# A change to a kernel

A Trainium2 kernel in Tile. Each change is traced through the code before it is run; then its result is given, and at the end why.

## The inputs

From the reference program:

~~~python
D_MODEL = 1024
BATCH = 1
SEQ = 512
DEPTH = 2
HEAD_DIM = 64
N_DIFF_HEADS = 6
DIFF_QK_DIM = HEAD_DIM // 2
N_GQA_HEADS = 6
N_GQA_KV_HEADS = 2
GQA_GROUP = N_GQA_HEADS // N_GQA_KV_HEADS
N_MEM_HEADS = 4
N_MEM = 256
GRID_W = 64
Q_BLOCK = 128
ROPE_THETA = 10000.0
NORM_EPS = 1e-6
DIFF_W = N_DIFF_HEADS * HEAD_DIM
GQA_W = N_GQA_HEADS * HEAD_DIM
GQA_KV_W = N_GQA_KV_HEADS * HEAD_DIM
MEM_W = N_MEM_HEADS * HEAD_DIM
D_MIX = DIFF_W + GQA_W + MEM_W
IN_SIZES = [DIFF_W, DIFF_W, DIFF_W, DIFF_W, GQA_W, GQA_KV_W, GQA_KV_W, GQA_W, MEM_W, MEM_W]
D_IN = sum(IN_SIZES)
IN_OFFSETS = [int(v) for v in np.cumsum(IN_SIZES)[:-1]]
N_MIXERS = 4
D_FF = 2816
EPS = 1e-6
S5_GROUP = 16
S5_GROUPS = D_MODEL // S5_GROUP
S5_STATE = 64
DT_MIN = 1e-3
DT_MAX = 1e-1
CONV_W = 31
GM_CHUNK = 128
GM_E = 2 * D_MODEL
GM_HEADS = 8
AT_HEADS = D_MODEL // HEAD_DIM
PATTERNS = ((128, 1), (512, 4), (2048, 16))
N_PATTERNS = len(PATTERNS)
BLOCK = 128
NUM_BUCKETS = 32
MAX_DISTANCE = 2048
def setup_inputs(seed=0):
    out = dict(first_inputs(seed))
    for name, value in second_inputs(seed + 1).items():
        if name != "x":
            out[name + "_2"] = value
    return out
def setup_inputs(seed=0):
    import zlib
    import numpy as np
    out = dict(_drawn_inputs(seed))
    spreads = {}
    factors = {'gqa_q_norm': 8.0,
     'gqa_k_norm': 8.0,
     'mem_norm': 8.0,
     's5_a_re_2': 200.0,
     's5_b_glu_2': 24.809,
     'cv_b_in_2': 8.0,
     'cv_dw_b_2': 6.848,
     'cv_ln_b_2': 8.0,
     'cv_b_out_2': 7.793,
     'diff_lambda': 4.411,
     'diff_subln': 8.0,
     's5_a_im_2': 38.928,
     's5_log_dt_2': 41.472,
     's5_b_re_2': 54.216,
     's5_b_im_2': 53.84,
     's5_c_re_2': 53.992,
     's5_c_im_2': 53.744}
    for name, (base, spread) in spreads.items():
        noise = np.random.default_rng([zlib.crc32(name.encode()), seed]).standard_normal(out[name].shape)
        drawn = base * np.exp(spread * noise) if base else spread * noise
        out[name] = __import__('jax').numpy.asarray(drawn.astype(out[name].dtype))
    for name, factor in factors.items():
        out[name] = (out[name] * factor).astype(out[name].dtype)
    return out
~~~

## The kernel

This version passes the check below. Parts that the changes do not touch are left out, as marked.

~~~python
import math
from contextlib import ExitStack
import concourse.bass as bass
import concourse.tile as tile
from concourse import mybir
from concourse.masks import make_identity
F32 = mybir.dt.float32
F32R = mybir.dt.float32r
I32 = mybir.dt.int32
AF = mybir.ActivationFunctionType
ALU = mybir.AluOpType
AX = mybir.AxisListType
P = 128
D = 1024
# ... lines 15 to 20 stand in the diff
    for l in range(2):
        for i in range(3):
            ent.append((("D", l, i), 8, 384))
        for i in range(2):
# ... lines 25 to 32 stand in the diff
        for s in range(2):
            if s == 1:
                if i == 0:
                    ent += [(("SI", h), 8, 512) for h in range(2)]
                    ent += [(("SG", h), 8, 256) for h in range(4)]
                    ent += [(("SO", h), 8, 512) for h in range(2)]
                else:
                    ent += [(("CI", f), 8, 256) for f in range(8)]
                    ent += [(("CO", h), 8, 512) for h in range(2)]
            for f in range(NF):
                ent.append((("U", i, s, f), 8, 256))
            for h in range(2):
                ent.append((("DN", i, s, h), NF, 512))
    plan, off = {}, 0
    for key, kt, n in ent:
# ... lines 48 to 54 left out
class Kern:
    def __init__(self, ctx, tc, aps):
        self.tc, self.nc, self.a = tc, tc.nc, aps
        nc = self.nc
        self.pool = ctx.enter_context(tc.tile_pool(name="sb", bufs=1))
        self.psp = ctx.enter_context(tc.tile_pool(name="ps", bufs=1, space=bass.MemoryType.PSUM))
        self.dram = ctx.enter_context(tc.tile_pool(name="dr", bufs=1, space=bass.MemoryType.DRAM))
# ... lines 62 to 74 stand in the diff
    def sb(self, shape, dt, tag, bufs):
        return self.pool.tile(shape, dt, tag=tag, bufs=bufs, name=self.name())
    def u4(self, shape, dt=F32):
        return self.sb(shape, dt, "u4", 10)
    def u8(self, shape, dt=F32):
        return self.sb(shape, dt, "u8", 6)
    def s2(self, shape, dt=F32):
# ... lines 82 to 91 stand in the diff
    def act(self, k):
        return (self.act0 if k < 4 else self.act1)[:, k % 4]
    def load(self, key):
        nc = self.nc
        kt, n, off = PLAN[key]
        for k0, nk in _groups(kt, n):
            c = nk * n
            o = off + P * k0 * n
            raw = self.sb([P, 1024], F32, "raw", 2)
            nc.sync.dma_start(out=raw[:, :c], in_=self.a["W"][o:o + P * c].rearrange("(p n) -> p n", n=c))
            h = self.sb([P, 1024], F32R, "w", 10)
            l = self.sb([P, 1024], F32R, "w", 10)
            nc.scalar.activation(h[:, :c], raw[:, :c], AF.Copy)
            nc.vector.tensor_tensor(out=l[:, :c], in0=raw[:, :c], in1=h[:, :c].bitcast(F32), op=ALU.subtract)
            for k in range(nk):
                yield h[:, k * n:(k + 1) * n], l[:, k * n:(k + 1) * n]
    def mm3(self, out, lhs, rhs, start, stop):
        mm = self.nc.tensor.matmul
        mm(out, lhs[0], rhs[0], start=start, stop=False)
        mm(out, lhs[0], rhs[1], start=False, stop=False)
        mm(out, lhs[1], rhs[0], start=False, stop=stop)
# ... lines 113 to 118 left out
    def atok(self, t):
        return [(self.act(k)[:, 0, t * P:(t + 1) * P], self.act(k)[:, 1, t * P:(t + 1) * P]) for k in range(8)]
# ... lines 121 to 137 left out
        nc.scalar.activation(xn, xt, AF.Square, accum_out=ss)
        r = self.rsq(ss, 1, D * EPS, 32.0)
        for hf in range(2):
# ... lines 141 to 143 left out
    def to_parts(self, src, dst):
        nc = self.nc
        tp = self.ps("tp", [P, 4, P])
        for i in range(4):
            nc.tensor.transpose(tp[:, i], src[:, i * P:(i + 1) * P], self.ident)
        self.splith(dst[:, :, 0], dst[:, :, 1], tp)
    def act_dest(self, t):
        def dest(k0):
            return (self.act0 if k0 == 0 else self.act1)[:, :, :, t * P:(t + 1) * P]
        return dest
    def chain(self, t, y0, ss0, ps1, gpost, mul, nxt, bias=None):
# ... lines 155 to 162 left out
        nc.scalar.activation(junk, src, AF.Square, accum_out=ss1)
# ... lines 164 to 172 left out
    def half0(self, ps, gpost, bias=None):
# ... lines 174 to 181 left out
        nc.scalar.activation(junk, src, AF.Square, accum_out=ss0)
# ... lines 183 to 188 left out
    def out_proj(self, key0, key1, lhs, gpost, mul, nxt, bias=None):
        ws = list(self.load(key0))
        ys = []
        for t in range(T):
            ps = self.pjav()
            for k in range(8):
                self.mm3(ps, lhs(k, t), ws[k], k == 0, k == 7)
            ys.append(self.half0(ps, gpost, bias))
        ws = list(self.load(key1))
        for t in range(T):
            ps = self.pjav()
            for k in range(8):
                self.mm3(ps, lhs(k, t), ws[k], k == 0, k == 7)
            self.chain(t, *ys[t], ps, gpost, mul, nxt, bias)
    def ffn(self, i, s, nxt, hook=None):
        nc = self.nc
        gts = []
        pair = None
        def gate(f, ps):
            nonlocal pair
            if f not in (4, 5) and f < 12:
                gt = self.u4([P, 2, 512], F32R)
            else:
                if f % 2 == 0:
                    pair = self.u8([P, 2, 2, 512], F32R)
# ... lines 214 to 234 stand in the diff
                    hook(0)
# ... lines 236 to 260 stand in the diff
            w = next(gen)
            for t in range(T):
                self.mm3(acc[t], lhs(k, t), w, k == 0, False)
        ws = list(gen)
        for t in range(T):
            for k in range(n1, NF):
                self.mm3(acc[t], lhs(k, t), ws[k - n1], False, k == NF - 1)
            self.chain(t, *ys[t], acc[t], gpost, 16.0, nxt)
    def attn(self, l, nxt):
        nc = self.nc
        v, g, act, mm = nc.vector, nc.gpsimd, nc.scalar, nc.tensor.matmul
        lam0 = 0.8 - 0.6 * math.exp(-0.3 * l)
        par = self.sb([P, 792], F32, "par", 1)
        rt = par[:, 0:512].rearrange("p (t e) -> p t e", t=T)
        nc.sync.dma_start(out=rt, in_=self.a["rope"])
        hg = par[:, 512:704]
        nc.sync.dma_start(out=hg, in_=self.a["hg"][l:l + 1, :].partition_broadcast(P))
# ... lines 278 to 283 stand in the diff
            gcs = self.u4([P, T, 2, 2, 64])
            for t in range(T):
                for cs in range(2):
                    for qk in range(2):
                        tb = rt[:, t, 64 + 32 * cs:96 + 32 * cs].rearrange("p (a f) -> p a f", a=2)
                        g.tensor_tensor(
                            out=gcs[:, t, cs, qk].rearrange("p (a h f) -> p a h f", a=2, h=2),
                            in0=tb.unsqueeze(2).to_broadcast([P, 2, 2, 16]),
                            in1=hg[:, 64 + 64 * qk:128 + 64 * qk].rearrange("p (a h f) -> p a h f", a=2, h=2),
                            op=ALU.mult)
            S["gcs"] = gcs
        def roped(ab, rq):
# ... lines 296 to 313 stand in the diff
            vS = self.u4([P, T, 2, P], F32R)
            S["D", ci] = qT, kT, vS
# ... lines 316 to 323 stand in the diff
                        o = 32 * cs + 16 * qk
                        v.tensor_tensor(
                            out=ab[:, cs, qk * P:qk * P + P].rearrange("p (g f) -> p g f", f=16),
                            in0=ps[:, qk * P:qk * P + P].rearrange("p (g f) -> p g f", f=16),
                            in1=rt[:, t, o:o + 16].unsqueeze(1).to_broadcast([P, 8, 16]), op=ALU.mult)
# ... lines 329 to 335 stand in the diff
                for qk in range(2):
                    s = rq[:, 4 * qk:4 * qk + 4]
                    if qk == 0:
                        w = st[:, 0:4].rearrange("p g (a c e) -> p g a c e", a=2, c=2)
                        h, lo = w[:, :, 0], w[:, :, 1]
                    else:
                        w = st[:, 4:8].rearrange("p g (c a e) -> p g c a e", a=2, c=2)
                        h, lo = w[:, :, :, 0], w[:, :, :, 1]
                    self.splith(h, lo, s.unsqueeze(2).to_broadcast([P, 4, 2, 32]))
# ... lines 345 to 353 stand in the diff
            vS = self.s2([P, T, P], F32R)
            S["G", ci] = qT, kT, vS
            gcs = S["gcs"]
# ... lines 357 to 364 stand in the diff
                act.activation(xn, ps[:, 0:256].rearrange("p (h e) -> p h e", h=4), AF.Copy)
                half_split(vS[:, t, 0:64], vS[:, t, 64:128], ps[:, 256:320])
                g.tensor_tensor(out=sq, in0=xn, in1=xn, op=ALU.mult)
# ... lines 368 to 374 stand in the diff
                ab = self.s2([P, 2, 4, 64])
                for cs in range(2):
                    v.tensor_tensor(out=ab[:, cs, 0:3], in0=xn[:, 0:3], in1=gcs[:, t, cs, 0].unsqueeze(1).to_broadcast([P, 3, 64]), op=ALU.mult)
# ... lines 378 to 384 stand in the diff
                            rq[:, 3].unsqueeze(1).to_broadcast([P, 2, 64]))
# ... lines 386 to 476 stand in the diff
            kind, ci, hd, t0 = u["id"]
            if kind != "D":
                return
            e, d, c = u["e"], u["d"], self.st(2)
# ... lines 481 to 483 left out
            g.tensor_copy(d1a[:, t0, 2 * ci + hd:2 * ci + hd + 1], d[:, 0:1])
        def unit_turn(u):
            kind, ci, hd, t0 = u["id"]
            e = u["e"]
            u["parts"] = []
            if kind == "M":
                for q in range(2):
                    tp = self.ps("tp", [P, 2, 2, P])
                    for i in range(2):
                        for kt in range(2):
                            nc.tensor.transpose(tp[:, i, kt], e[:, 2 * q + i, kt * P:(kt + 1) * P], self.ident)
# ... lines 495 to 497 left out
                    lo = ptl[:, ks, c].rearrange("p k (t c) -> p t k c", t=2)
# ... lines 499 to 501 left out
            for i in range(1 if kind == "D" else 2):
                c = slice((t0 + i) * P, (t0 + i + 1) * P)
                tp = self.ps("tp", [P, T, P])
# ... lines 505 to 511 left out
        def unit_av(u):
            kind, ci, hd, t0 = u["id"]
            if kind == "D" and t0 % 2 == 0:
                return
            vS = S["M"][2] if kind == "M" else S[kind, ci][2]
            head = kind, ci, hd
            if head not in S:
                S[head] = self.ps("av")
            acc = S[head]
            nk = 2 if kind == "M" else T
            for hf in ((0, 1) if kind == "M" else (t0 // 2,)):
                c = slice(hf * 256, hf * 256 + 256)
                for kt in range(nk):
                    vs = {"D": lambda: vS[:, kt, hd], "G": lambda: vS[:, kt], "M": lambda: vS[:, kt, hd]}[kind]()
                    kp = kt + 2 * (hd % 2) if kind == "M" else kt
                    mm(acc[:, c], vs, pth[:, kp, c], start=(kt == 0), stop=False)
                    mm(acc[:, c], vs, ptl[:, kp, c], start=False, stop=(kt == nk - 1))
            u["done"] = kind == "M" or t0 >= 2
        def unit_out(u):
            if not u.get("done"):
                return
            kind, ci, hd, t0 = u["id"]
            acc = S[kind, ci, hd]
            ot = self.s2([P, 512])
            act.activation(ot, acc, AF.Copy)
            o = self.ps("tp", [P, T, 64])
            for t in range(T):
                mm(o[:, t], ot[:, t * P:(t + 1) * P], self.fold, start=True, stop=True)
            mix = S["mix"]
            if kind != "D":
                col = 384 + (3 * ci + hd) * 64 if kind == "G" else 768 + hd * 64
# ... lines 543 to 549 stand in the diff
            act.activation(os[:, 0], o, AF.Copy)
            g.tensor_tensor(out=os[:, 1], in0=os[:, 0], in1=os[:, 0], op=ALU.mult)
            ss, q = self.st(T), self.st(T)
            g.tensor_tensor(out=q, in0=d1a[:, :, head], in1=d1a[:, :, head], op=ALU.mult)
            g.tensor_scalar(out=q, in0=q, scalar1=64 * EPS, scalar2=None, op0=ALU.mult)
            v.tensor_reduce(out=ss, in_=os[:, 1], axis=AX.X, op=ALU.add)
# ... lines 556 to 616 stand in the diff
        self.out_proj(("O", l, 0), ("O", l, 1), lambda k, t: self.atok(t)[k], gpost, 32.0, nxt)
    def round_(self, out, x, mul):
        m = 12582912.0
        self.nc.vector.tensor_scalar(out=out, in0=x, scalar1=mul, scalar2=m, op0=ALU.mult, op1=ALU.add)
# ... lines 621 to 623 left out
    def small(self, n):
        return self.sb([P, n], F32, f"sm{n}", 10)
    def exp_(self, out, x, n):
        nc = self.nc
        v = nc.vector
        y, k, p, a, b = (self.small(n) for _ in range(5))
# ... lines 630 to 641 left out
        for src, dst in ((a, i), (b, j)):
# ... lines 643 to 646 left out
    def sincos(self, cos, sin, y, n):
# ... lines 648 to 670 left out
        m, mm, od, ev = (self.small(n) for _ in range(4))
# ... lines 672 to 710 left out
    def s5_params(self):
# ... lines 712 to 720 left out
        dt, mag, t0 = self.small(32), self.small(32), self.small(32)
# ... lines 722 to 763 left out
        for hf in range(2):
# ... lines 765 to 774 left out
    def s5_batch(self, b):
# ... lines 776 to 789 left out
        for ri in range(2):
# ... lines 791 to 806 left out
        kp = self.ps("av", [P, 4, 32])
# ... lines 808 to 810 left out
        wv = self.u8([P, 4, 512])
        for ri in range(2):
            tp = self.ps("tp", [P, 4, P])
# ... lines 814 to 819 left out
        m2 = self.u4([P, 2, 2, 4, 64])
# ... lines 821 to 839 left out
    def s5(self, nxt):
# ... lines 841 to 844 left out
        def w_in(ch):
            ws = list(self.load(("SI", ch)))
            for t in range(T):
                ps = self.ps("pj")
                for k, a in enumerate(self.atok(t)):
                    self.mm3(ps, a, ws[k], k == 0, k == 7)
                for hf in range(2):
                    nc.scalar.activation(xs[2 * ch + hf][:, :, t], ps[:, hf * 256:hf * 256 + 256].rearrange("p (j h) -> p j h", h=32), AF.Copy)
                yield
        N = [dict() for _ in range(8)]
        def block(n):
            return xs[n // 2][:, 4 * (n % 2):4 * (n % 2) + 4]
        def enter(n):
            s = N[n]
            s["wv"] = wv = self.u8([P, 4, 512])
            nc.sync.dma_start(out=wv, in_=self.mats[n, :, 0])
            s["td"] = td = self.u8([P, 4, 512])
            nc.sync.dma_start(out=td, in_=self.mats[n, :, 1])
            x = block(n)
            tp = self.ps("tp", [P, 4, P])
            for j in range(4):
# ... lines 866 to 883 stand in the diff
                v.tensor_tensor_scan(out=r[:, ri], data0=td[:, 1], data1=m1[:, ri], initial=0.0, op0=ALU.mult, op1=ALU.add)
            s["r"], s["m1"], s["m2"] = r, m1, m2
        def rotate_back(n):
            s = N[n]
            r, m1, m2, wv = s["r"], s["m1"], s["m2"], s["wv"]
            cb = wv[:, 2].unsqueeze(1).to_broadcast([P, 2, 512])
            sb = wv[:, 3].unsqueeze(1).to_broadcast([P, 2, 512])
            v.tensor_tensor(out=m1, in0=r, in1=cb, op=ALU.mult)
            v.tensor_tensor(out=m2, in0=r, in1=sb, op=ALU.mult)
            s4 = r.rearrange("p r (j c) -> p r j c", j=4)
            a4 = m1.rearrange("p r (j c) -> p r j c", j=4)
            b4 = m2.rearrange("p r (j c) -> p r j c", j=4)
# ... lines 896 to 902 left out
            yp = self.ps("av")
# ... lines 904 to 912 left out
        def turned(n):
            gb = N[n]["gb"]
            tp = self.ps("tp", [P, 4, P])
# ... lines 916 to 919 left out
        for _ in w_in(0):
# ... lines 921 to 923 left out
        late = []
        for i in range(8 + len(stages) - 1):
# ... lines 926 to 935 left out
            if rest is None:
                for n in late:
                    turned(n)
                late = []
        zt = []
        for f2 in range(4):
            ws = list(self.load(("SG", f2)))
            z2 = self.u8([P, 2, 2, 512], F32R)
            for ff in range(2):
# ... lines 945 to 949 left out
                sg, gf = self.s2([P, 512]), self.s2([P, 512])
# ... lines 951 to 953 left out
                v.tensor_tensor(out=gf, in0=gf, in1=sg, op=ALU.mult)
                self.splith(z2[:, ff, 0], z2[:, ff, 1], gf)
            zt.append(z2)
# ... lines 957 to 959 left out
    def conv(self, nxt):
        nc, v, g = self.nc, self.nc.vector, self.nc.gpsimd
        par = self.sb([P, 792], F32, "par", 1)
        cp = par[:, 0:288].rearrange("p (f e) -> p f e", f=8)
        nc.sync.dma_start(out=cp, in_=self.a["cvp"])
        wh = self.sb([P, 8, 31], F32R, "cvh", 1)
        wl = par[:, 288:536].rearrange("p (f e) -> p f e", f=8)
        v.tensor_copy(wh, cp[:, :, 5:36])
        v.tensor_tensor(out=wl, in0=cp[:, :, 5:36], in1=wh.bitcast(F32), op=ALU.subtract)
        ones = self.sb([P, P], F32, "ones", 1)
        g.memset(ones, 1.0)
        npe = self.NTAP
        mean = None
# ... lines 973 to 990 stand in the diff
            dg = self.u8([P, 2, 8, P], F32R), self.u4([P, 2, npe - 8, P], F32R)
            for p, w in enumerate((wh.bitcast(F32), wl)):
                for d, a, n in ((dg[0], 0, 8), (dg[1], 8, npe - 8)):
                    g.tensor_tensor(out=d[:, p], in0=self.ident.unsqueeze(1).to_broadcast([P, n, P]),
                                    in1=w[:, f, a:a + n].unsqueeze(2).to_broadcast([P, n, P]), op=ALU.mult)
            pc = self.ps("pj")
            for i in range(npe):
                d = dg[0][:, :, i] if i < 8 else dg[1][:, :, i - 8]
                self.mm3(pc, (d[:, 0], d[:, 1]), (zz[:, 0, i:i + 512], zz[:, 1, i:i + 512]), i == 0, i == npe - 1)
            if f % 2 == 0:
                ca = self.u4([P, 2, 512])
            a = ca[:, f % 2]
            v.tensor_scalar(out=a, in0=z[:, npe:npe + 512], scalar1=cp[:, f, 5 + npe:6 + npe], scalar2=cp[:, f, 2:3], op0=ALU.mult, op1=ALU.add)
            for i in range(npe + 1, 31):
                v.scalar_tensor_tensor(out=a, in0=z[:, i:i + 512], scalar=cp[:, f, 5 + i:6 + i], in1=a, op0=ALU.mult, op1=ALU.add)
            v.tensor_tensor(out=a, in0=a, in1=pc, op=ALU.add)
            cs.append(a)
            if mean is None:
                mean = self.ps("av")
            nc.tensor.matmul(mean, ones, a, start=(f == 0), stop=(f == 7))
        var = self.ps("pj")
# ... lines 1012 to 1023 left out
        rs = self.ps("pj")
# ... lines 1025 to 1031 left out
        bias = self.gain(18)
# ... lines 1033 to 1090 left out
def _layout(np, a):
    from numpy import ascontiguousarray as cont
    W = np.empty(WSIZE, np.float32)
    def put(key, w):
        kt, n, off = PLAN[key]
        v = w.reshape(kt, P, n).transpose(1, 0, 2)
        for k0, nk in _groups(kt, n):
            o = off + P * k0 * n
            W[o:o + P * nk * n] = v[:, k0:k0 + nk].reshape(-1)
    for l in range(2):
        w = a["w_in"][l]
        dq, dk, dv, dg, gq, gk, gvv, gg, mq, mg = np.split(w, np.cumsum([384, 384, 384, 384, 384, 128, 128, 384, 256])[:9], axis=1)
        for i in range(3):
            c = slice(128 * i, 128 * i + 128)
            put(("D", l, i), np.concatenate([dq[:, c], dk[:, c], dv[:, c]], 1))
        for i in range(2):
            put(("G", l, i), np.concatenate([gq[:, 192 * i:192 * i + 192], gk[:, 64 * i:64 * i + 64], gvv[:, 64 * i:64 * i + 64]], 1))
# ... lines 1108 to 1115 stand in the diff
        for s in range(2):
            w1, w3, w2 = a["ffn_w1_2"][i, s], a["ffn_w3_2"][i, s], a["ffn_w2_2"][i, s]
            for f in range(NF):
                c = slice(P * f, P * f + P)
                put(("U", i, s, f), np.concatenate([w1[:, c], w3[:, c]], 1))
            for h in range(2):
                put(("DN", i, s, h), w2[:, 512 * h:512 * h + 512])
    si = a["s5_w_in_2"][0][:, perm]
    sg = a["s5_w_glu_2"][0][perm][:, perm]
    so = a["s5_w_out_2"][0][perm]
    for h in range(2):
        put(("SI", h), si[:, 512 * h:512 * h + 512])
        put(("SO", h), so[:, 512 * h:512 * h + 512])
        put(("CO", h), a["cv_w_out_2"][0][:, 512 * h:512 * h + 512])
    for h in range(4):
        put(("SG", h), sg[:, 256 * h:256 * h + 256])
    ci = a["cv_w_in_2"][0]
    for f in range(8):
        put(("CI", f), np.concatenate([ci[:, P * f:P * f + P], ci[:, D + P * f:D + P * f + P]], 1))
# ... lines 1135 to 1172 left out
def kernel(**inputs):
# ... lines 1174 to 1179 left out
    for name in _ORDER:
        v = arrays[name]
        given[f"in_{name}"] = v
        args.append(nc.dram_tensor(f"in_{name}", v.shape, mybir.dt.from_np(v.dtype), kind="ExternalInput").ap())
    args.append(nc.dram_tensor("out_0", (P, T * D), F32, kind="ExternalOutput").ap())
# ... lines 1185 to 1188 left out
~~~

## The check

Each version is built for the chip and then run in the instruction-level simulator with its race detector on. The run must end, and the outputs must be finite and agree with the reference within bounds. A version can fail by a data race, a semaphore race, a deadlock, NaN or inf, wrong values, a read of memory that it has not written, or a refusal by the build. The simulator fills memory that was never written with NaN and refuses most reads of bytes that still belong to an earlier tile. Tile gives a tile its slot at its first write; tiles of one tag take their slots in the order in which the code first writes them, while other ready work may be reordered; a deadlock over slots is found when the kernel is built. The race detector takes semaphore waits and drains, with what follows from them, as order. Queue order serves between TensorE's matmuls and transposes, except in the row-tile case below; on another engine it does not order a compute instruction's write after an earlier compute instruction's read, whatever the distance. It also counts as data races, when nothing orders them, two engines on one PSUM bank and 32-partition quadrant, reads included; two matmuls from different row tiles of one tiling mode into one bank and quadrant; and two Pool instructions in which different Q7 cores both read or both write the same 16 partitions, the cores being counted from each operand's start partition. A wait on an engine's compute instruction covers its earlier compute instructions. Most reads of SBUF or PSUM bytes last written under another tensor's name are refused, padding included.

## Change 1, to the kernel above

~~~diff
--- before.py
+++ after.py
@@ -15,6 +15,7 @@
 T = 4
 EPS = 1e-6
 NF = 22
+DEFAULT = {"after": [2], "order": "DGDGDM", "fill": [["T2", 10.0, 1], ["T3", 28.0, 1], ["G0", 10, 1], ["T0", 4, 1.5], ["D1", 3, 1], ["G1", 0, 2], ["T1", 8.0, 1], ["D2", 15.0, 1], ["KV", 27.0, 1.5], ["MQ", 30.0, 1.5]]}
 ALL = ("a0", "a1", "f00", "s5", "f01", "f10", "cv", "f11")
 def _plan():
     ent = []
@@ -25,8 +26,8 @@
             ent.append((("G", l, i), 8, 320))
         ent.append((("MKV", l), 8, 512))
         ent.append((("MQ", l), 8, 256))
-        for i in range(2):
-            ent.append((("GT", l, i), 8, 512))
+        for i in range(4):
+            ent.append((("GT", l, i), 8, 256))
         for i in range(2):
             ent.append((("O", l, i), 8, 512))
     for i in range(2):
@@ -62,13 +63,15 @@
         self.cnt = 0
         self.ident = self.sb([P, P], F32, "ident", 1)
         make_identity(nc, self.ident)
+        self.identr = self.sb([P, P], F32R, "identr", 1)
+        nc.vector.tensor_copy(self.identr, self.ident)
         self.mh = self.sb([P, 1], F32, "mh", 1)
         nc.gpsimd.memset(self.mh, -0.5)
         self.fold = self.sb([P, 64], F32, "fold", 1)
         nc.vector.tensor_tensor(out=self.fold, in0=self.ident[:, 0:64], in1=self.ident[:, 64:128], op=ALU.add)
         self.act0 = self.sb([P, 4, 2, 512], F32R, "act0", 1)
         self.act1 = self.sb([P, 4, 2, 512], F32R, "act1", 1)
-        self.flip = 0
+        self.flip = self.turn = 0
     def name(self):
         self.cnt += 1
         return f"t{self.cnt}"
@@ -82,10 +85,15 @@
         return self.sb(shape, dt, "s2", 5)
     def st(self, n):
         return self.sb([P, n], F32, "st", 24)
-    def ps(self, tag, shape=None):
-        bufs = {"big": 2, "pj": 1, "av": 1, "tp": 2}[tag]
-        shape = shape or ([P, 2, 512] if tag == "big" else [P, 512])
-        return self.psp.tile(shape, F32, tag=tag, bufs=bufs, name=self.name())
+    def ps(self, tag, shape=None, dt=F32):
+        bufs = {"sc": 3, "s1": 1, "pj": 1, "av": 1, "tp": 2}[tag]
+        return self.psp.tile(shape or [P, 512], dt, tag=tag, bufs=bufs, name=self.name())
+    def pair(self):
+        self.turn ^= 1
+        return self.ps("sc"), self.ps("sc" if self.turn else "s1")
+    def pj2(self):
+        self.flip ^= 1
+        return self.ps("pj" if self.flip else "s1")
     def pjav(self):
         self.flip ^= 1
         return self.ps("pj" if self.flip else "av")
@@ -214,21 +222,21 @@
                 gt = pair[:, f % 2]
             sg = self.s2([P, 512])
             gg = self.s2([P, 512])
-            nc.scalar.activation(sg, ps[:, 0], AF.Silu)
-            nc.vector.tensor_tensor(out=gg, in0=sg, in1=ps[:, 1], op=ALU.mult)
+            nc.scalar.activation(sg, ps[0], AF.Silu)
+            nc.vector.tensor_tensor(out=gg, in0=sg, in1=ps[1], op=ALU.mult)
             self.splith(gt[:, 0], gt[:, 1], gg)
             gts.append(gt)
         for f0 in range(0, NF, 2):
             if f0 == 0:
                 ws = [list(self.load(("U", i, s, f))) for f in (0, 1)]
-                pss = [self.ps("big") for f in (0, 1)]
+                pss = [self.pair() for f in (0, 1)]
                 for hf in range(2):
                     c = slice(hf * 256, hf * 256 + 256)
                     for f in (0, 1):
                         for ab in range(2):
                             for k in range(8):
                                 w = [v[:, ab * P:ab * P + P] for v in ws[f][k]]
-                                self.mm3(pss[f][:, ab, c], w, (self.act(k)[:, 0, c], self.act(k)[:, 1, c]), k == 0, k == 7)
+                                self.mm3(pss[f][ab][:, c], w, (self.act(k)[:, 0, c], self.act(k)[:, 1, c]), k == 0, k == 7)
                 for f in (0, 1):
                     gate(f, pss[f])
                 if hook:
@@ -236,25 +244,23 @@
             else:
                 for f in (f0, f0 + 1):
                     ws = list(self.load(("U", i, s, f)))
-                    ps = self.ps("big")
+                    ps = self.pair()
                     for ab in range(2):
                         for k in range(8):
                             w = [v[:, ab * P:ab * P + P] for v in ws[k]]
-                            self.mm3(ps[:, ab], w, (self.act(k)[:, 0], self.act(k)[:, 1]), k == 0, k == 7)
+                            self.mm3(ps[ab], w, (self.act(k)[:, 0], self.act(k)[:, 1]), k == 0, k == 7)
                     gate(f, ps)
                     if hook:
                         hook(f - 1)
         gpost = self.gpost_tile(12 + 3 * i + 2 * s)
         def lhs(k, t):
             return [gts[k][:, p, t * P:(t + 1) * P] for p in range(2)]
-        bg = [self.ps("big"), self.ps("big")]
-        acc = [bg[t // 2][:, t % 2] for t in range(T)]
+        acc = [*self.pair(), *self.pair()]
         for k, w in enumerate(self.load(("DN", i, s, 0))):
             for t in range(T):
                 self.mm3(acc[t], lhs(k, t), w, k == 0, k == NF - 1)
         ys = [self.half0(acc[t], gpost) for t in range(T)]
-        b2 = self.ps("big")
-        acc = [self.ps("pj"), self.ps("av"), b2[:, 0], b2[:, 1]]
+        acc = [self.ps("pj"), self.ps("av"), *self.pair()]
         gen = self.load(("DN", i, s, 1))
         n1 = 14
         for k in range(n1):
@@ -278,6 +284,8 @@
         sub = par[:, 704:768]
         d1a = par[:, 768:792].rearrange("p (t h) -> p t h", t=T)
         S = {}
+        PRM = getattr(self, "PRM", None) or DEFAULT
+        AFTER = PRM["after"]
         def tables():
             g.tensor_scalar(out=sub, in0=hg[:, 0:64], scalar1=0.5 * (1.0 - lam0) * 8.0, scalar2=None, op0=ALU.mult)
             g.tensor_scalar(out=hg[:, 64:128], in0=hg[:, 64:128], scalar1=0.125, scalar2=None, op0=ALU.mult)
@@ -296,18 +304,18 @@
             g.tensor_tensor(out=rq[:, :, 0], in0=ab[:, 0, :, 0], in1=ab[:, 1, :, 1], op=ALU.subtract)
             g.tensor_tensor(out=rq[:, :, 1], in0=ab[:, 0, :, 1], in1=ab[:, 1, :, 0], op=ALU.add)
         def turn(st, lo, n, dst, t):
-            tp = self.ps("tp", [P, 4, P])
+            tp = self.ps("tp", [P, 4, P], F32R)
             for i in range(n):
-                nc.tensor.transpose(tp[:, i], st[:, lo + i].bitcast(F32), self.ident)
-            act.activation(dst[:, 0:n, t * P:(t + 1) * P], tp[:, 0:n], AF.Copy)
+                nc.tensor.transpose(tp[:, i], st[:, lo + i], self.identr)
+            act.activation(dst[:, 0:n, t * P:(t + 1) * P], tp[:, 0:n].bitcast(F32), AF.Copy)
         def half_split(h, lo, src):
             act.activation(h, src, AF.Copy, scale=0.5)
             v.scalar_tensor_tensor(out=lo, in0=src, scalar=0.5, in1=h.bitcast(F32), op0=ALU.mult, op1=ALU.subtract)
-        def proj(ps, lhs, ws):
+        def proj(ps, lhs, ws, n):
             for k in range(8):
                 self.mm3(ps, lhs[k], ws[k], k == 0, k == 7)
                 if k == 3:
-                    yield
+                    yield 0
         def chunk_d(ci):
             qT = self.u8([P, 4, 512], F32R)
             kT = self.u8([P, 4, 512], F32R)
@@ -316,8 +324,8 @@
             ws = list(self.load(("D", l, ci)))
             late = None
             for t in range(T):
-                ps = self.ps("pj")
-                yield from proj(ps[:, 0:384], self.atok(t), ws)
+                ps = self.pj2()
+                yield from proj(ps[:, 0:384], self.atok(t), ws, 384)
                 ab = self.s2([P, 2, 256])
                 for cs in range(2):
                     for qk in range(2):
@@ -329,7 +337,7 @@
                 self.splith(vS[:, t, :, 0:64], vS[:, t, :, 64:128], ps[:, 256:384].rearrange("p (h e) -> p h e", h=2))
                 rq = self.s2([P, 8, 32])
                 roped(ab.rearrange("p c (g h f) -> p c g h f", h=2, f=16), rq.rearrange("p g (h f) -> p g h f", h=2))
-                yield
+                yield 1
                 if late:
                     late()
                 st = self.u4([P, 8, P], F32R)
@@ -345,9 +353,8 @@
                 def late(st=st, t=t):
                     turn(st, 0, 4, qT, t)
                     turn(st, 4, 4, kT, t)
-            yield
+            yield 1
             late()
-            yield
         def chunk_g(ci):
             qT = self.u8([P, 3, 512], F32R)
             kT = self.u4([P, 2, 512], F32R)
@@ -357,8 +364,8 @@
             ws = list(self.load(("G", l, ci)))
             late = None
             for t in range(T):
-                ps = self.ps("pj")
-                yield from proj(ps[:, 0:320], self.atok(t), ws)
+                ps = self.pj2()
+                yield from proj(ps[:, 0:320], self.atok(t), ws, 320)
                 sq = self.s2([P, 4, 64])
                 xn = self.s2([P, 4, 64])
                 q4 = xn
@@ -368,7 +375,7 @@
                 ss = self.st(4)
                 v.tensor_reduce(out=ss, in_=sq, axis=AX.X, op=ALU.add)
                 r = self.rsq(ss, 4, 64 * EPS, 8.0)
-                yield
+                yield 1
                 if late:
                     late()
                 v.tensor_tensor(out=xn, in0=q4, in1=r.unsqueeze(2).to_broadcast([P, 4, 64]), op=ALU.mult)
@@ -378,7 +385,6 @@
                     v.tensor_tensor(out=ab[:, cs, 3], in0=xn[:, 3], in1=gcs[:, t, cs, 1], op=ALU.mult)
                 rq = sq
                 roped(ab.rearrange("p c h (a x f) -> p c (h a) x f", a=2, x=2), rq.rearrange("p h (a x f) -> p (h a) x f", a=2, x=2))
-                yield
                 st = self.u4([P, 5, P], F32R)
                 self.splith(st[:, 0:3, 0:64], st[:, 0:3, 64:128], rq[:, 0:3])
                 self.splith(st[:, 3].rearrange("p (c e) -> p c e", c=2), st[:, 4].rearrange("p (c e) -> p c e", c=2),
@@ -386,91 +392,97 @@
                 def late(st=st, t=t):
                     turn(st, 0, 3, qT, t)
                     turn(st, 3, 2, kT, t)
-            yield
+            yield 1
             late()
-            yield
-        def chunk_mem():
+        def chunk_mkv():
             memT = [self.u8([P, 4, 2, 256], F32R) for _ in range(2)]
             gn = self.gain(4 + l)
             for m in range(2):
                 mt = self.u4([P, D])
                 nc.sync.dma_start(out=mt, in_=self.a["mem"][:, m * D:(m + 1) * D])
                 self.prenorm(mt, gn, lambda k0: memT[k0 // 4][:, :, :, m * P:(m + 1) * P], m)
-                yield
             kT = self.u8([P, 4, 2, 256], F32R)
             vS = self.u4([P, 2, 4, P], F32R)
             ws = list(self.load(("MKV", l)))
             for m in range(2):
-                ps = self.ps("pj")
-                yield from proj(ps, [[memT[k // 4][:, k % 4, p, m * P:(m + 1) * P] for p in range(2)] for k in range(8)], ws)
+                ps = self.pj2()
+                yield from proj(ps, [[memT[k // 4][:, k % 4, p, m * P:(m + 1) * P] for p in range(2)] for k in range(8)], ws, 512)
                 st = self.u4([P, 4, 2, P], F32R)
                 kv = ps[:, 0:256].rearrange("p (h e) -> p h e", h=4).unsqueeze(2).to_broadcast([P, 4, 2, 64])
                 self.splith(st[:, :, 0].rearrange("p h (c e) -> p h c e", c=2), st[:, :, 1].rearrange("p h (c e) -> p h c e", c=2), kv)
                 half_split(vS[:, m, :, 0:64], vS[:, m, :, 64:128], ps[:, 256:512].rearrange("p (h e) -> p h e", h=4))
-                yield
+                yield 1
                 s8 = st.rearrange("p h c e -> p (h c) e")
                 k8 = kT.rearrange("p h c n -> p (h c) n")
                 turn(s8, 0, 4, k8[:, 0:4], m)
                 turn(s8, 4, 4, k8[:, 4:8], m)
+            S["MKV"] = kT, vS
+        def chunk_mq():
             qT = self.u8([P, 4, 512], F32R)
-            S["M"] = qT, kT, vS
+            S["M"] = qT, *S["MKV"]
             ws = list(self.load(("MQ", l)))
             for t in range(T):
-                ps = self.ps("pj")
-                yield from proj(ps[:, 0:256], self.atok(t), ws)
+                ps = self.pj2()
+                yield from proj(ps[:, 0:256], self.atok(t), ws, 256)
                 st = self.s2([P, 4, P], F32R)
                 q4 = ps[:, 0:256].rearrange("p (h e) -> p h e", h=4)
                 act.activation(st[:, :, 0:64], q4, AF.Copy, scale=0.125)
                 v.scalar_tensor_tensor(out=st[:, :, 64:128], in0=q4, scalar=0.125, in1=st[:, :, 0:64].bitcast(F32), op0=ALU.mult, op1=ALU.subtract)
-                yield
+                yield 1
                 turn(st, 0, 4, qT, t)
-        def chunk_gate(gc):
-            ws = list(self.load(("GT", l, gc)))
-            for t in range(T):
-                ps = self.ps("pj")
-                yield from proj(ps, self.atok(t), ws)
+        def chunk_gate(q, after=False):
+            ws = list(self.load(("GT", l, q)))
+            for t in (0, 2):
+                ps = self.pj2()
+                for i in range(2):
+                    if i:
+                        yield 0
+                    for k in range(8):
+                        self.mm3(ps[:, 256 * i:256 * i + 256], self.atok(t + i)[k], ws[k], k == 0, k == 7)
                 th = self.s2([P, 512])
                 act.activation(th, ps, AF.Tanh, scale=0.5)
-                v.scalar_tensor_tensor(out=th, in0=th, scalar=1.0, in1=ps, op0=ALU.add, op1=ALU.mult)
-                mc = S["mix"][:, t, gc * 512:(gc + 1) * 512]
-                v.tensor_tensor(out=mc, in0=mc, in1=th, op=ALU.mult)
-                if gc == 1:
-                    yield
-                    for hf in range(2):
-                        self.to_parts(S["mix"][:, t, hf * 512:(hf + 1) * 512], self.act_dest(t)(hf * 4))
-                yield
+                mc = S["mix"][:, t:t + 2, q * 256:(q + 1) * 256]
+                two = "p (t c) -> p t c"
+                t3 = th.rearrange(two, t=2)
+                v.scalar_tensor_tensor(out=t3 if after else mc, in0=t3, scalar=1.0, in1=ps.rearrange(two, t=2), op0=ALU.add, op1=ALU.mult)
+                if after:
+                    v.tensor_tensor(out=mc, in0=mc, in1=t3, op=ALU.mult)
+                yield 1
         def exps(u):
             sc = u["sc"]
-            m = sc.shape[1]
-            u["e"] = e = self.u4(list(sc.shape))
+            m = 4 if u["id"][0] == "M" else 2
+            u["e"] = e = self.u4([P, m, 1024 // m])
             mx = self.st(m)
-            v.tensor_reduce(out=mx, in_=sc, axis=AX.X, op=ALU.max, negate=True)
-            for i in range(m):
-                act.activation(e[:, i], sc[:, i], AF.Exp, bias=mx[:, i:i + 1], accum_out=u["d"][:, i:i + 1])
+            for q in range(2):
+                w = m // 2
+                part = sc[q].rearrange("p (i k) -> p i k", i=w)
+                v.tensor_reduce(out=mx[:, q * w:q * w + w], in_=part, axis=AX.X, op=ALU.max, negate=True)
+                for i in range(q * w, q * w + w):
+                    act.activation(e[:, i], part[:, i - q * w], AF.Exp, bias=mx[:, i:i + 1], accum_out=u["d"][:, i:i + 1])
         def unit_scores(u):
             kind, ci, hd, t0 = u["id"]
             if kind == "D":
                 qT, kT, _ = S["D", ci]
-                sc = self.ps("big")
+                sc = self.ps("sc"), self.ps("sc")
                 for m in range(2):
-                    mm(sc[:, m], qT[:, 2 * hd + m, t0 * P:(t0 + 1) * P], kT[:, 2 * hd + m], start=True, stop=True)
+                    mm(sc[m], qT[:, 2 * hd + m, t0 * P:(t0 + 1) * P], kT[:, 2 * hd + m], start=True, stop=True)
                 u["d"] = self.st(2)
             elif kind == "G":
                 qT, kT, _ = S["G", ci]
-                sc = self.ps("big")
+                sc = self.ps("sc"), self.ps("sc")
                 for m in range(2):
                     t = t0 + m
                     for p in range(2):
-                        mm(sc[:, m], qT[:, hd, t * P:(t + 1) * P], kT[:, p], start=(p == 0), stop=(p == 1))
+                        mm(sc[m], qT[:, hd, t * P:(t + 1) * P], kT[:, p], start=(p == 0), stop=(p == 1))
                 if t0 == 0:
                     S["d", ci, hd] = self.st(T)
                 u["d"] = S["d", ci, hd][:, t0:t0 + 2]
             else:
                 qT, kT, _ = S["M"]
-                sc = self.ps("big", [P, T, 256])
+                sc = self.ps("sc"), self.ps("sc")
                 for t in range(T):
                     for p in range(2):
-                        mm(sc[:, t], qT[:, hd, t * P:(t + 1) * P], kT[:, hd, p], start=(p == 0), stop=(p == 1))
+                        mm(sc[t // 2][:, 256 * (t % 2):256 * (t % 2) + 256], qT[:, hd, t * P:(t + 1) * P], kT[:, hd, p], start=(p == 0), stop=(p == 1))
                 u["d"] = S["d", "M", hd] = self.st(T)
             u["sc"] = sc
         def unit_mix(u):
@@ -543,7 +555,11 @@
                 d = S["d", ci if kind == "G" else "M", hd]
                 r = self.st(T)
                 v.reciprocal(out=r, in_=d)
-                v.tensor_tensor(out=mix[:, :, col:col + 64], in0=o, in1=r.unsqueeze(2).to_broadcast([P, T, 64]), op=ALU.mult)
+                mh = mix[:, :, col:col + 64]
+                os = mh if col // 256 in AFTER else self.s2([P, T, 64])
+                v.tensor_tensor(out=os, in0=o, in1=r.unsqueeze(2).to_broadcast([P, T, 64]), op=ALU.mult)
+                if os is not mh:
+                    g.tensor_tensor(out=mh, in0=mh, in1=os, op=ALU.mult)
                 return
             head = 2 * ci + hd
             os = self.s2([P, 2, T, 64])
@@ -556,61 +572,101 @@
             g.tensor_tensor(out=q, in0=q, in1=ss, op=ALU.add)
             self.pow_(q, T)
             mh = mix[:, :, head * 64:head * 64 + 64]
-            g.tensor_tensor(out=mh, in0=os[:, 0], in1=q.unsqueeze(2).to_broadcast([P, T, 64]), op=ALU.mult)
-            g.tensor_tensor(out=mh, in0=mh, in1=sub.unsqueeze(1).to_broadcast([P, T, 64]), op=ALU.mult)
+            sb = sub.unsqueeze(1).to_broadcast([P, T, 64])
+            g.tensor_tensor(out=os[:, 0], in0=os[:, 0], in1=sb, op=ALU.mult)
+            qb = q.unsqueeze(2).to_broadcast([P, T, 64])
+            if head // 4 in AFTER:
+                g.tensor_tensor(out=mh, in0=os[:, 0], in1=qb, op=ALU.mult)
+            else:
+                g.tensor_tensor(out=os[:, 0], in0=os[:, 0], in1=qb, op=ALU.mult)
+                g.tensor_tensor(out=mh, in0=mh, in1=os[:, 0], op=ALU.mult)
         for _ in chunk_d(0):
             pass
         tables()
         S["mix"] = self.sb([P, T, D], F32, "x", 1)
         pth = self.u8([P, T, 512], F32R)
         ptl = self.u8([P, T, 512], F32R)
-        units = [dict(id=("D", ci, hd, t)) for ci in range(3) for hd in range(2) for t in range(T)]
-        units += [dict(id=("G", ci, hd, t)) for ci in range(2) for hd in range(3) for t in (0, 2)]
-        units += [dict(id=("M", 0, hd, 0)) for hd in range(4)]
+        units, count = [], {"D": 0, "G": 0, "M": 0}
+        for kind in PRM["order"]:
+            ci = count[kind]
+            count[kind] += 1
+            if kind == "D":
+                units += [dict(id=("D", ci, hd, t)) for hd in range(2) for t in range(T)]
+            elif kind == "G":
+                units += [dict(id=("G", ci, hd, t)) for hd in range(3) for t in (0, 2)]
+            else:
+                units += [dict(id=("M", 0, hd, 0)) for hd in range(4)]
         n = len(units)
-        fill = [(8, chunk_d(1)), (16, chunk_d(2)), (24, chunk_g(0)), (30, chunk_g(1)), (36, chunk_mem()), (n + 6, chunk_gate(0))]
-        def step(i):
-            nonlocal fill
-            k = 2
-            while fill and k > 0:
-                try:
-                    next(fill[0][1])
-                    k -= 1
-                except StopIteration:
-                    fill.pop(0)
+        def gate_of(u):
+            kind, ci, hd, t = u["id"]
+            return {"D": 2 * ci + hd, "G": 6 + 3 * ci + hd, "M": 12 + hd}[kind] // 4
+        chunks = {"D1": chunk_d(1), "D2": chunk_d(2), "G0": chunk_g(0), "G1": chunk_g(1), "KV": chunk_mkv(), "MQ": chunk_mq()}
+        first = lambda kind, ci: min(i for i in range(n) if units[i]["id"][:2] == (kind, ci))
+        due = {"D1": first("D", 1), "D2": first("D", 2), "G0": first("G", 0), "G1": first("G", 1), "KV": first("M", 0), "MQ": first("M", 0)}
+        start = {}
+        for q in range(4):
+            chunks[f"T{q}"] = chunk_gate(q, q in AFTER)
+            own = [i for i in range(n) if gate_of(units[i]) == q]
+            heads = [i for i in own if units[i]["id"][3] >= {"D": 3, "G": 2, "M": 0}[units[i]["id"][0]]]
+            if q in AFTER:
+                due[f"T{q}"], start[f"T{q}"] = n + 10, max(heads) + 3
+            else:
+                due[f"T{q}"] = min(heads) + 4
+        fill = [dict(at=max(at, start.get(nm, -1)), by=by, due=due[nm], gen=chunks[nm]) for nm, at, by in PRM["fill"]]
+        half = False
+        def advance(end):
+            nonlocal half
+            f = fill[0]
+            half = False
+            for y in f["gen"]:
+                if y == end:
+                    half = end == 0
+                    return
+            fill.pop(0)
+        def ends():
+            if half:
+                advance(1)
+        def starts(i):
+            while fill and fill[0]["at"] <= i:
+                ends()
+                if fill:
+                    fill[0]["at"] += fill[0]["by"]
+                    advance(0)
         def need(i):
-            while fill and i < n and fill[0][0] <= i:
-                for _ in fill[0][1]:
-                    pass
-                fill.pop(0)
+            late = [k for k, f in enumerate(fill) if f["due"] <= i]
+            for _ in range(max(late) + 1 if late else 0):
+                while True:
+                    m = len(fill)
+                    advance(1)
+                    if len(fill) < m:
+                        break
         unit_scores(units[0])
         unit_scores(units[1])
         exps(units[0])
-        for i in range(n + 2):
-            if i + 2 < n:
-                need(i + 2)
+        for i in range(n + 3):
+            need(i + 2)
             if i + 2 < n:
                 unit_scores(units[i + 2])
             if i + 1 < n:
                 exps(units[i + 1])
             if 0 <= i - 1 < n:
                 unit_low(units[i - 1])
-            first = i < n and units[i]["id"][0] == "M" and units[i]["id"][2] == 0
-            if first:
+            ends()
+            mem0 = i < n and units[i]["id"][0] == "M" and units[i]["id"][2] == 0
+            if mem0:
                 unit_av(units[i - 1])
             if i < n:
                 unit_mix(units[i])
                 unit_turn(units[i])
-            if 0 <= i - 1 < n and not first:
+            if 0 <= i - 1 < n and not mem0:
                 unit_av(units[i - 1])
             if 0 <= i - 2 < n:
                 unit_out(units[i - 2])
-            step(i)
-        for _, f in fill:
-            for _ in f:
-                pass
-        for _ in chunk_gate(1):
-            pass
+            starts(i)
+        need(n + 100)
+        for t in range(T):
+            for hf in range(2):
+                self.to_parts(S["mix"][:, t, hf * 512:(hf + 1) * 512], self.act_dest(t)(hf * 4))
         self.x = self.sb([P, T, D], F32, "x", 1)
         nc.sync.dma_start(out=self.x, in_=self.xsrc)
         gpost = self.gpost_tile(2 + l)
@@ -866,18 +922,17 @@
                 nc.tensor.transpose(tp[:, j], x[:, j].rearrange("p t h -> p (t h)"), self.ident)
             s["u"] = u = self.s2([P, 4, P])
             nc.scalar.activation(u, tp, AF.Copy)
-            s["vv"] = vv = self.ps("big")
+            s["vv"] = vv = self.pair()
             for ri in range(2):
                 for j in range(4):
-                    nc.tensor.matmul(vv[:, ri, j * P:j * P + P], wv[:, ri, j * P:j * P + P], u[:, j], start=True, stop=True)
+                    nc.tensor.matmul(vv[ri][:, j * P:j * P + P], wv[:, ri, j * P:j * P + P], u[:, j], start=True, stop=True)
         def rotate(n):
             s = N[n]
             wv, td, vv = s["wv"], s["td"], s["vv"]
             m1, m2, r = self.u4([P, 2, 512]), self.u4([P, 2, 512]), self.u4([P, 2, 512])
-            cb = wv[:, 2].unsqueeze(1).to_broadcast([P, 2, 512])
-            sb = wv[:, 3].unsqueeze(1).to_broadcast([P, 2, 512])
-            v.tensor_tensor(out=m1, in0=vv, in1=cb, op=ALU.mult)
-            v.tensor_tensor(out=m2, in0=vv, in1=sb, op=ALU.mult)
+            for ri in range(2):
+                v.tensor_tensor(out=m1[:, ri], in0=vv[ri], in1=wv[:, 2], op=ALU.mult)
+                v.tensor_tensor(out=m2[:, ri], in0=vv[ri], in1=wv[:, 3], op=ALU.mult)
             g.tensor_tensor(out=m1[:, 0], in0=m1[:, 0], in1=m2[:, 1], op=ALU.add)
             v.tensor_tensor(out=m1[:, 1], in0=m1[:, 1], in1=m2[:, 0], op=ALU.subtract)
             for ri in (1, 0):
@@ -973,18 +1028,18 @@
         cs = []
         for f in range(8):
             ws = list(self.load(("CI", f)))
-            ps = self.ps("big")
+            ps = self.pair()
             halves = [slice(0, 256), slice(256, 512)] if f == 0 else [slice(0, 512)]
             for c in halves:
                 for ab in range(2):
                     for k in range(8):
                         w = [p[:, ab * P:ab * P + P] for p in ws[k]]
-                        self.mm3(ps[:, ab, c], w, (self.act(k)[:, 0, c], self.act(k)[:, 1, c]), k == 0, k == 7)
+                        self.mm3(ps[ab][:, c], w, (self.act(k)[:, 0, c], self.act(k)[:, 1, c]), k == 0, k == 7)
             sg = self.s2([P, 512])
-            nc.scalar.activation(sg, ps[:, 1], AF.Sigmoid, bias=cp[:, f, 1:2])
+            nc.scalar.activation(sg, ps[1], AF.Sigmoid, bias=cp[:, f, 1:2])
             z = self.u4([P, 542])
             g.memset(z[:, 0:30], 0.0)
-            v.scalar_tensor_tensor(out=z[:, 30:542].rearrange("p (c t) -> p t c", t=T), in0=ps[:, 0].rearrange("p (t c) -> p t c", t=T),
+            v.scalar_tensor_tensor(out=z[:, 30:542].rearrange("p (c t) -> p t c", t=T), in0=ps[0].rearrange("p (t c) -> p t c", t=T),
                                    scalar=cp[:, f, 0:1], in1=sg.rearrange("p (t c) -> p t c", t=T), op0=ALU.add, op1=ALU.mult)
             zz = self.u8([P, 2, 542], F32R)
             self.splith(zz[:, 0], zz[:, 1], z)
@@ -1108,8 +1163,9 @@
         put(("MKV", l), a["w_mem_kv"][l])
         put(("MQ", l), mq)
         gates = np.concatenate([dg, gg, mg], 1)
+        for i in range(4):
+            put(("GT", l, i), gates[:, 256 * i:256 * i + 256])
         for i in range(2):
-            put(("GT", l, i), gates[:, 512 * i:512 * i + 512])
             put(("O", l, i), a["w_out"][l][:, 512 * i:512 * i + 512])
     perm = np.arange(D).reshape(2, 32, 16).transpose(1, 0, 2).reshape(-1)
     for i in range(2):
~~~

### Trace

1. Hunks in order:
- `DEFAULT` adds unit order "DGDGDM", `after` [2] and the fill list.
- `GT` becomes four plan entries of width 256.
- `identr` (F32R, 512 bytes) and `turn` are added.
- PSUM tags become sc 3, s1 1, pj 1, av 1, tp 2, with `pair` and `pj2` as helpers.
- `ffn` uses pairs of one-bank tiles.
- In `attn`, `turn` transposes in F32R, `proj` and the chunks yield 0 or 1, and memory is split into mkv and mq.
- `chunk_gate` runs per quarter, writing or multiplying `mix`. `exps` and `unit_scores` use pairs.
- `unit_out` multiplies into `mix` or writes it. The driver is new: `due`, `start`, `need`, `starts`, `ends`.
- `s5` and `conv` use pairs, and `_layout` packs the four gate pieces.

2. Is PSUM within eight banks? Before: big 2 x 2 banks + pj 1 + av 1 + tp 2 = 8. After: 3 + 1 + 1 + 1 + 2 = 8. Each tile takes one 2 KiB bank, [P, 512] F32 by default. `pair` gives sc + s1 when `turn` becomes 0, and sc + sc when it becomes 1. Two calls in `ffn` for `acc` take three sc and one s1, all distinct. The `b2` replacement takes one pair beside pj and av. The count closes.

3. Plan and layout for gates: `_plan` gives `(("GT", l, i), 8, 256)` for i in 0..3 and `_layout` puts `gates[:, 256 * i:256 * i + 256]` for the same four. The total is 8 x 1024 columns in both versions. They agree.

4. F32R transpose: `tp` is F32R, `st` is F32R and `identr` is F32R, written by `nc.vector.tensor_copy(self.identr, self.ident)` before any use. The Trainium skill's PSUM page says a transpose writes the input dtype uncast, so output and input dtypes match, and the 4-byte elements keep their places. The reader takes `tp[:, 0:n].bitcast(F32)`, and only the n written blocks. This closes.

5. `exps`: for M, m = 4, w = 2, and each part is [P, 2, 256]. For D and G, w = 1 and each part is [P, 1, 512]. `e` is [P, 4, 256] or [P, 2, 512]. Bias columns match. In `unit_scores`, M writes `sc[t // 2]` at 256 * (t % 2). Each group finishes before the next opens in that bank, so `start` clears no unfinished sum.

6. Driver numbers. Units by "DGDGDM": D0 = 0..7, G0 = 8..13, D1 = 14..21, G1 = 22..27, D2 = 28..35, M = 36..39, n = 40.
`due` for chunks: G0 8, D1 14, G1 22, D2 28, KV 36, MQ 36.
Finishing units by gate quarter:
- q0 (heads 0..3): 3, 7, 17, 21, so due T0 = 3 + 4 = 7.
- q1 (heads 4..7): G0 hd0 at 9, hd1 at 11, D2 at 31 and 35, so due T1 = 13.
- q2 (heads 8..11): G0 hd2 at 13, G1 at 23, 25, 27. It is in AFTER, so due T2 = 50 and start T2 = 30.
- q3 (M): 36..39, due T3 = 40.

7. Does a quarter outside AFTER get written before the heads multiply? `unit_out(units[3])` runs at i = 5. `need(7)` runs at the top of i = 5 and T0 has due 7, so T0's `out=... mc` comes before `mh = mh * os`. T1 has due 13, needed at i = 11, where unit 9 goes out. T3 has due 40, needed at i = 38, where unit 36 goes out. Those quarters are ordered correctly.

8. Is T2 held until its heads are in? The `fill` list keeps the order of `PRM["fill"]`: index 0 T2, 1 T3, 2 G0, 3 T0, 4 D1, 5 G1, 6 T1, 7 D2, 8 KV, 9 MQ. Nothing sorts it. T2 has at = max(30, 10.0) = 30.
- i = 0..4: `starts(i)` tests `fill[0]["at"] <= i`, that is 30 <= i, which is false. Nothing runs. `need(2)` to `need(6)` find no due at or below the argument.
- i = 5: `need(7)`: late = [3] (T0). `for _ in range(max(late) + 1 if late else 0)` makes 4 rounds, each running `advance(1)` on `fill[0]` until it is popped. The first round exhausts T2, then T3, G0 and T0.
So T2's `at` of 30 guards only the path through `starts`. The path through `need` drains every predecessor of a due entry and does not look at `at`.

9. What T2 does at i = 5: `chunk_gate(2, after=True)`, t = 0: matmuls for t 0 and 1, Tanh into `th`, then `scalar_tensor_tensor(out=t3 ...)`, then `v.tensor_tensor(out=mc, in0=mc, in1=t3, op=ALU.mult)` with `mc = S["mix"][:, 0:2, 512:768]`. Who wrote those bytes under this name? `S["mix"] = self.sb([P, T, D], F32, "x", 1)` only makes the tile. No `unit_out` has written it: at i = 2, 3 and 4 units 0..2 have no `done`, since D with t0 = 0 or 2 returns from `unit_av` early and t0 = 1 sets `done` False. The writers of quarter 2 are units 13, 23, 25 and 27, going out at i = 15, 25, 27 and 29. The multiply is therefore the first access to the tile, and reads bytes never written under its name.

10. Could `self.PRM` override this? `getattr(self, "PRM", None) or DEFAULT` takes the attribute if it exists. No printed line sets it, and the diff adds none, so DEFAULT applies.
Could scheduling repair it? The later writes to the same columns are ordered after this read by the dependency tracking. They would also overwrite the gate: with 2 in AFTER, `os = mh`, so the head's output replaces the product and the gate would be lost. Wrong values would follow if the read were allowed.

11. Remaining places, briefly. u8 has 6 slots. D2's two tiles are first written at i = 17, while pth, ptl, D1 q/k and G1 q are live, which makes 7. D1 is released once unit 21's scores are issued at i = 19. Those need sc and `e` slots only: gcs, D1 vS, G1 kT, D2 vS, two st and up to four `e` tiles make 10 of 10 for u4. The blocked transposes hold tp, but unit 21's scores do not need tp. Other ready work may go ahead, so this wait looks resolvable, with some risk. In `s5`, `rotate` reads `vv[ri]` as one PSUM input with `wv` in SBUF, which is legal.

12. Weighing. The certain fault is T2 draining at i = 5 in the first attention layer, reading `mix` columns 512..767 with no writer before it on any schedule. A slot cycle over u8 is only possible, though it would be met at build. Overwritten gating is a consequence that comes later. The forecast is a refused read of memory not written under this tile's name.

Verdict before the run: it reads memory that it has not written, or goes out of bounds (chance of passing: 4 in 100).

### Result

The version read memory that it had not written, or went out of bounds.

~~~text
RuntimeError: Attempt to read data for sbuf tensor t81_473 (id: 66) accessed memory that's potentially conflicting with
  - t7_77 (line 79, 
~~~

## Trying a fix

Steps 8 and 9 found this. t81_473 is likely `S["mix"]`; t7_77, whose line 79 is the shared allocation in `sb`, is likely the earlier tile of tag "x". The message is cut. `fill` must be in due order, so that `need` drains only due entries.

~~~diff
--- before.py
+++ after.py
@@ -614,4 +614,5 @@
                 due[f"T{q}"] = min(heads) + 4
         fill = [dict(at=max(at, start.get(nm, -1)), by=by, due=due[nm], gen=chunks[nm]) for nm, at, by in PRM["fill"]]
+        fill.sort(key=lambda f: f["due"])
         half = False
         def advance(end):
~~~

Order becomes T0, G0, T1, D1, G1, D2, KV, MQ, T3, T2. T0 writes `mix` first; T2, at 30 or later, follows unit 27's output at 29. KV stays before MQ. The new risk is u8: D2 and later KV each ask for a seventh tile of six. D1's scores and KV's second projection can go ahead and free slots, so the build should find no deadlock. Errors hidden behind the first read remain possible. Chance of passing: 77 in 100.

The patched version passed the check.

The run confirms that the sorted queue closes the refused read, that the build finds no slot deadlock, and that the values agree; the patched version was not run on a chip. It cures the fault: T2 stays behind the other entries and reads `mix` after its heads. The patch gives up the listed order: D1, `at` 3, and G1, `at` 0, now wait behind T1. `need` still ignores `at`, so a changed `due` needs care. That `t81_473` is `mix` rests on left-out lines.

## Why change 1 failed

The rule is in the check's text: most reads of bytes last written under another tensor's name are refused, and this one was. In the earlier kernel `chunk_gate(0)` stood last in the queue and, at two yields a trip, first multiplied at i = 31, after unit 27, the last of its heads in that order, had gone out at i = 29. `chunk_gate(1)` ran after the loop. So heads had written `mix` before a gate multiplied it.

A chip's result would be wrong too (not run): the heads' `os = mh` writes later replace the gated columns, so the gate is lost.

The trace in hindsight. The forecast before the first run was right. Steps 8 and 9 decided it, and both hold.

Step 11 miscounts u4: `gcs` is last read by `chunk_g(1)`, and G1 stands before D2 in `fill`, so `gcs` need not be live when D2's tiles are first written. Its doubt, a slot cycle over u8, is settled: the patched version also starts D2 at i = 15, so D2 again waits for D1's tiles, and it builds. The u8 risk which the fix calls new was in change 1 as well, and change 1 had already passed the build, since its read was refused in the simulator. Step 10 rested on `self.PRM` not being set in the left-out lines.

To carry over. When a work queue gains an entry with an earliest start, check every path that drains the queue, forced draining of predecessors included, against that bound, and find who wrote the bytes which the entry reads at the earliest trip that can reach it.
